# A change to a kernel

A Trainium2 kernel in raw Bass. Each change is traced through the code before it is run; then its result is given, and at the end why.

## The inputs

From the reference program:

~~~python
D_MODEL = 1024
BATCH = 1
SEQ = 512
DEPTH = 1
DEC_BATCH = 8
DEC_SEQ = 4
PAST_LEN = 2048
PAGE_SIZE = 128
HEAD_DIM = 64
RWKV_HEADS = D_MODEL // (2 * HEAD_DIM)
C_A = RWKV_HEADS * HEAD_DIM
R_DECAY = 32
R_ICLR = 32
R_GATE = 96
RW_IN = 3 * C_A + R_DECAY + R_ICLR + R_GATE
NSA_HEADS = D_MODEL // (2 * HEAD_DIM)
NSA_KV_HEADS = 2
NSA_GROUP = NSA_HEADS // NSA_KV_HEADS
C_B = NSA_HEADS * HEAD_DIM
KV_W = 2 * NSA_KV_HEADS * HEAD_DIM
CMP_LEN = 32
CMP_STRIDE = 16
CMP_RATIO = CMP_LEN // CMP_STRIDE
CMP_HIDDEN = HEAD_DIM
SEL_BLOCK = 64
N_SEL = 16
WINDOW = 512
Q_BLOCK = 64
OFF_Q = RW_IN
OFF_KVC = OFF_Q + C_B
OFF_KVS = OFF_KVC + KV_W
OFF_KVW = OFF_KVS + KV_W
OFF_NG = OFF_KVW + KV_W
OFF_MG = OFF_NG + 3 * NSA_HEADS
N_IN = OFF_MG + 2 * D_MODEL
N_GROUPS = 4
EXPERTS_PER_GROUP = 8
N_EXPERTS = N_GROUPS * EXPERTS_PER_GROUP
TOP_K = 2
D_EXPERT = D_MODEL // 2
MOE_BLOCK = 128
RMS_EPS = 1e-6
GN_EPS = 64e-5
NEG_INF = -1e30
FORCE_SCORE = 1e6
F32 = jnp.float32
~~~

The reference program's inputs, by name, type and shape:

~~~text
x_prompt: float32 [1, 512, 1024]
x_sample: float32 [8, 4, 1024]
cache_cmp_kv: float32 [1, 160, 128, 2, 2, 64]
cache_slc_kv: float32 [1, 160, 128, 2, 2, 64]
cache_win_kv: float32 [1, 8, 512, 2, 2, 64]
state_wkv: float32 [1, 8, 8, 64, 64]
state_shift: float32 [1, 8, 1696]
page_table: int32 [8, 16]
norm1: float32 [1, 1024]
w_in: float32 [1, 1024, 5048]
mu_shift: float32 [1, 1696]
w0: float32 [1, 512]
w_decay_up: float32 [1, 32, 512]
a0: float32 [1, 512]
w_iclr_up: float32 [1, 32, 512]
w_gate_up: float32 [1, 96, 512]
k_k: float32 [1, 512]
k_a: float32 [1, 512]
r_k: float32 [1, 8, 64]
ln_x_w: float32 [1, 512]
ln_x_b: float32 [1, 512]
q_norm: float32 [1, 64]
kc_norm: float32 [1, 64]
ks_norm: float32 [1, 64]
kw_norm: float32 [1, 64]
cmp_pe_k: float32 [1, 32, 64]
cmp_w1_k: float32 [1, 32, 64, 64]
cmp_b1_k: float32 [1, 64]
cmp_w2_k: float32 [1, 64, 64]
cmp_pe_v: float32 [1, 32, 64]
cmp_w1_v: float32 [1, 32, 64, 64]
cmp_b1_v: float32 [1, 64]
cmp_w2_v: float32 [1, 64, 64]
w_branch_a: float32 [1, 512, 1024]
w_branch_b: float32 [1, 512, 1024]
w_out: float32 [1, 1024, 1024]
norm2: float32 [1, 1024]
w_route_group: float32 [1, 1024, 4]
b_route_group: float32 [1, 4]
w_route_expert: float32 [1, 1024, 32]
b_route_expert: float32 [1, 32]
w_exp_gate: float32 [1, 32, 1024, 512]
w_exp_up: float32 [1, 32, 1024, 512]
w_exp_down: float32 [1, 32, 512, 1024]
~~~

## The kernel

This version passes the check below. Parts that the changes do not touch are left out, as marked.

~~~python
from contextlib import ExitStack
import concourse.bass as bass
from concourse import mybir
import numpy as np
F32 = mybir.dt.float32
F32R = mybir.dt.float32r
I32 = mybir.dt.int32
U32 = mybir.dt.uint32
ALU = mybir.AluOpType
ACT = mybir.ActivationFunctionType
AX_X = mybir.AxisListType.X
P = 128
D = 1024
KC = D // P
TPR, NB, TS = 512, 8, 4
TSM = NB * TS
T = TPR + TSM
TH = T // 2
HD = 64
RW_IN = 1696
CH = 64
NCH = TPR // CH + 1
TP = NCH * CH
LV = 5
# ... lines 25 to 29 left out
NE, CAP = 32, 64
# ... lines 31 to 36 left out
def shape_constants():
# ... lines 38 to 43 left out
    s, t = p[:, None] % CH, np.arange(CH)[None, :]
    for name, same in (("p", np.ones((P, CH), bool)), ("s", s // TS == t // TS)):
        c["gram_" + name] = np.concatenate([(s < t) & same, (s <= t) & same], 1)
        c["lvl0_" + name] = np.concatenate([(t < s) & (t // 2 == s // 2) & same, (s < t) & (t // 2 == s // 2) & same], 1)
    c["eye2"] = (s == t)
    lv = []
    for l in range(1, LV + 1):
        b = 2 ** l
        lv.append((s // (2 * b) == t // (2 * b)) & (s // b % 2 == 0) & (t // b % 2 == 1))
    c["levels"] = np.concatenate(lv, 1)
    tok = np.arange(T)
    start = np.where(tok < TPR, tok % CH == 0, tok % TS == 0)
    c["restart"] = np.repeat((~start)[None, :], P, 0)
    c["seq"] = ((p % CH)[:, None] // TS == np.arange(NB)[None, :])
# ... lines 58 to 61 left out
    nb = np.arange(TSM)
# ... lines 63 to 70 left out
    c["rowtok"] = np.concatenate([(p[:, None] < TSM) & (p[:, None] // TS == 4 * h + b4[None, :]) & (p[:, None] % TS == st[None, :]) for h in range(2)], 1)
# ... lines 72 to 94 left out
        self.eng, self.sem, self.n = eng, sem, 0
# ... lines 96 to 99 left out
def in_halves(ps):
    return ps.rearrange("p (b n) -> p b n", b=2)[:, :, 0:TH]
def two(ap):
    return ap.rearrange("p (b n) -> p b n", b=2)
def project_inputs(nc, io, PS, sem, cst, z):
    with ExitStack() as ctx:
        def t(name, shape, dt=F32):
            return ctx.enter_context(nc.sbuf_tensor(name, shape, dt))
# ... lines 108 to 122 left out
        for s, (kind, width) in enumerate(slabs):
            if kind == "T" and width == 512:
                units += [(s, "T", 128 * j, 128, 4 * s + j) for j in range(4)]
            elif kind == "T":
                units += [(s, "T", 0, 64, 12), (s, "T", 64, 96, 13)]
            else:
                units += [(s, kind, i, min(P, T - i * P), width) for i in range(5)]
# ... lines 130 to 146 left out
        with nc.Block() as block:
            @block.sync
            def _(sp):
                sp.dma_start(cst[:], io["consts"]).then_inc(cst_in, 16)
                for i in range(2):
                    cs = slice(i * KC // 2, (i + 1) * KC // 2)
# ... lines 153 to 165 left out
            def _(pool):
                nc.gpsimd.memset(z[:, 12:14, :], 0.0).then_inc(zeroed, 1)
                n_st = [0] * NEV
                for k, (s, kind, i, rows, width) in enumerate(tok_units):
                    e = k % NEV
                    pool.wait_ge(normed, k + 1)
                    r = slice(i * P, i * P + rows)
                    if kind == "q":
                        pool.dma_start(io["q_dram"][r, :], ev[0:rows, e, :]).then_inc(stored[e], 16)
                    elif kind == "kvcs":
# ... lines 176 to 181 left out
                    n_st[e] += 16 if kind == "q" else 32
# ... lines 183 to 187 left out
            def _(pe):
                pe.wait_ge(cst_in, 16)
                for c in range(KC):
                    pe.wait_ge(squared, c + 1)
                    o = slice(c * 128, c * 128 + 128)
                    nc.tensor.matmul(PS[:, 3072:3584], cst["ones"], sq[:, c, 0:512], start=(c == 0), stop=(c == KC - 1))
                    last = nc.tensor.matmul(PS[:, 3584:3584 + TSM], cst["ones"], sq[:, c, 512:T],
                                            start=(c == 0), stop=(c == KC - 1))
                last.then_inc(sumsq, 1)
                for i, (s, kind, a, m, b) in enumerate(units):
# ... lines 198 to 200 left out
                    if kind == "T":
# ... lines 202 to 218 left out
            def _(act):
# ... lines 220 to 229 left out
                for i, (s, kind, a, m, b) in enumerate(units):
                    if kind == "T":
                        if i % 2 == 0:
                            act.wait_ge(mm_done, i + 1)
                            nc.scalar.activation(two(z[0:m, b, 0:T]), unit_psum(i), ACT.Copy).then_inc(evac_act, 1)
# ... lines 235 to 239 left out
                    if kind == "kvwg":
                        nc.scalar.activation(gate[0:m, k % NEV, :], unit_psum(i)[:, 256:280], ACT.Sigmoid).then_inc(gated, 1)
                        nc.scalar.activation(ev[0:m, k % NEV, 0:256], unit_psum(i)[:, 0:256], ACT.Copy).then_inc(evac_act, 1)
                    else:
                        nc.scalar.activation(ev[0:m, k % NEV, :], unit_psum(i), ACT.Copy).then_inc(evac_act, 1)
# ... lines 245 to 248 left out
            def _(dve):
                link = Chain(dve, dchain)
                dve.wait_ge(sumsq, 1)
                link(nc.vector.tensor_scalar(rstd[:], PS[:, 3072:3072 + T], 1.0 / D, RMS_EPS, ALU.mult, ALU.add))
# ... lines 253 to 259 left out
                    nc.vector.scalar_tensor_tensor(out=hT[:, c, :], in0=xT[:, c, :], scalar=io["P"]("norm1", c),
                                                   in1=rstd[:], op0=ALU.mult, op1=ALU.mult).then_inc(h_ready, 1)
                dve.wait_ge(zeroed, 1)
                for i, (s, kind, a, m, b) in enumerate(units):
                    if kind == "T" and i % 2 == 1:
                        dve.wait_ge(mm_done, i + 1)
                        nc.vector.tensor_copy(two(z[0:m, b, 0:T]), unit_psum(i)).then_inc(evac_dve, 1)
                for k, (s, kind, i, m, width) in enumerate(tok_units):
                    nh, lo, g = {"q": (8, 0, 0), "kvcs": (2, 256, 1), "kvwg": (2, 0, 2)}[kind]
# ... lines 269 to 273 left out
                    link(nc.vector.tensor_scalar(ssh[0:m, 0:nh], ssh[0:m, 0:nh], 1.0 / HD, RMS_EPS, ALU.mult, ALU.add))
# ... lines 275 to 277 left out
                    link(nc.vector.tensor_tensor(v, v, ssh[0:m, 0:nh].unsqueeze(2).to_broadcast([m, nh, HD]), ALU.mult))
                    nc.vector.tensor_tensor(v, v, gains[0:m, g, :].unsqueeze(1).to_broadcast([m, nh, HD]),
                                            ALU.mult).then_inc(normed, 1)
def rwkv(nc, io, PS, sem, cst, z):
    Pm = io["P"]
    with ExitStack() as ctx:
        def t(name, shape, dt=F32):
            return ctx.enter_context(nc.sbuf_tensor(name, shape, dt))
# ... lines 286 to 291 left out
        AR = t("r_AR", [P, 4, 2, TP])
        BK = t("r_BK", [P, 4, 2, TP])
# ... lines 294 to 298 left out
        wgu = t("r_wgu", [96, 512])
        shift = t("r_shift", [P, 14, NB])
        wc = t("r_wc", [P, 4, NCH - 1 + NB])
# ... lines 302 to 311 stand in the diff
        S = t("r_S", [P, 4, HD])
        Yt = io["Yt"] = t("r_Y", [P, NCH, 4, HD])
        S0 = E3[:, :, 0:512].rearrange("p a (b i) -> p a b i", b=NB)
        SAT = t("r_SAT", [P, 4, 2, CH])
# ... lines 316 to 318 left out
        st1, st2 = t("r_st1", [P, NCH * 4]), t("r_st2", [P, NCH * 4])
        par_in, lora_w, s0_in = sem("r_par_in"), sem("r_lora_w"), sem("r_s0_in")
        mixed, lora_in, lora_mm = sem("r_mixed"), sem("r_lora_in"), sem("r_lora_mm")
        lora_out, kk2_ready, kk_mm, kk_used = sem("r_lora_out"), sem("r_kk2"), sem("r_kkmm"), sem("r_kkused")
# ... lines 323 to 329 stand in the diff
                                                   sem("r_sf_out"))
        gn_ready, back_mm, back_out, oa_ready, out_dma = (sem("r_gn"), sem("r_back_mm"), sem("r_back_out"),
                                                          sem("r_oa"), sem("r_out_dma"))
# ... lines 333 to 336 left out
        tok_mm = sem("r_tok_mm")
# ... lines 338 to 340 left out
        dchain, achain, s_init = sem("r_dchain"), sem("r_achain"), sem("r_s_init")
        def wide(k):
            return PS[:, (k % 4) * 1024:(k % 4) * 1024 + T]
        def mmT(k, m, lhsT, rhs):
            nc.tensor.matmul(wide(k)[0:m, 0:512], lhsT, rhs[:, 0:512], start=True, stop=True)
            return nc.tensor.matmul(wide(k)[0:m, 512:T], lhsT, rhs[:, 512:T], start=True, stop=True)
# ... lines 347 to 362 stand in the diff
                return ap.rearrange("p (n two b) -> p n two b", two=2, b=b)[:, :, odd, :]
            return ap.rearrange("p a (n two b) -> p a n two b", two=2, b=b)[:, :, :, odd, :]
        def packed(ap, l):
            b = 2 ** (l + 1)
            return ap.rearrange("p (n b) -> p n b", b=b) if len(ap.shape) == 2 else ap.rearrange("p a (n b) -> p a n b", b=b)
        def xl(l):
            return slice(l * CH, (l + 1) * CH)
        with nc.Block() as block:
            @block.sync
            def _(sp):
# ... lines 373 to 379 left out
                sp.wait_ge(s_out, NCH - 1)
# ... lines 381 to 397 left out
            def _(pool):
# ... lines 399 to 401 left out
                cs = slice(8, 12)
                shift_rows(G_, link, cs)
                mu = Pm("mu", 8, 4).unsqueeze(2).to_broadcast([P, 4, T])
                link(G_.tensor_tensor(zm[:, cs, 0:T], zm[:, cs, 0:T], mu, ALU.mult))
                link(G_.tensor_tensor(zm[:, cs, 0:T], zm[:, cs, 0:T], z[:, cs, 0:T], ALU.add))
                pool.sem_inc(v_mixed, 1)
                link(G_.memset(zm[:, :, T:TP], 0.0))
                for tile in (BK, AR):
# ... lines 410 to 412 left out
                link(G_.memset(SAT[:], 0.0))
                link(G_.memset(S[:], 0.0))
                pool.sem_inc(s_init, 1)
# ... lines 416 to 418 left out
                for at, end, n in ((0, TPR, CH), (TPR, T, TS)):
# ... lines 420 to 425 left out
            def _(dve):
                link = Chain(dve, dchain)
                V = nc.vector
                def bc(ap, shape):
                    return ap.to_broadcast(shape)
# ... lines 431 to 434 left out
                for cs in (slice(12, 14), slice(4, 8), slice(0, 4)):
                    shift_rows(V, link, cs)
                    for c in range(cs.start, cs.stop):
                        V.scalar_tensor_tensor(out=zm[:, c, 0:T], in0=zm[:, c, 0:T], scalar=Pm("mu", c), in1=z[:, c, 0:T],
                                               op0=ALU.mult, op1=ALU.add).then_inc(mix_done, 1)
# ... lines 440 to 449 left out
                for c in range(4):
                    link(V.tensor_tensor_scan(L[:, c, 0:T], cst["restart"], lw[:, c, 0:T], 0.0, ALU.mult, ALU.add))
# ... lines 452 to 462 left out
                for c in range(4):
                    link(V.tensor_scalar(a_[:, c, 0:T], a_[:, c, 0:T], 1.0, Pm("k_a", c), ALU.subtract, ALU.mult))
                    link(V.scalar_tensor_tensor(out=k_[:, c, 0:T], in0=a_[:, c, 0:T], scalar=1.0, in1=k_[:, c, 0:T],
                                                op0=ALU.add, op1=ALU.mult))
                dve.wait_ge(exps, 1)
                link(V.scalar_tensor_tensor(out=AR[:, :, 0, 0:T], in0=kk[:, :, 0:T], scalar=-1.0, in1=KD[:, :, 0:T],
                                            op0=ALU.mult, op1=ALU.mult))
                dve.wait_ge(exps, 2)
                link(V.tensor_tensor(AR[:, :, 1, 0:T], r_[:, :, 0:T], BD[:, :, 0:T], ALU.mult))
                dve.wait_ge(exps, 3)
                link(V.tensor_tensor(BK[:, :, 0, 0:T], kka[:, :, 0:T], E3[:, :, 0:T], ALU.mult))
                link(V.tensor_tensor(BK[:, :, 1, 0:T], k_[:, :, 0:T], E3[:, :, 0:T], ALU.mult))
# ... lines 475 to 482 left out
                for c in range(4):
                    dve.wait_ge(bonus_mm, c + 1)
                    link(V.tensor_tensor(a_[:, c, 0:T], wide(c), v_[:, c, 0:T], ALU.mult))
# ... lines 486 to 517 stand in the diff
                    link(V.reduce_sum(m, Yt[:, c], AX_X))
                    link(V.tensor_scalar(m, m, 1.0 / HD, None, ALU.mult))
# ... lines 520 to 540 stand in the diff
                    e = expd[pr % 2]
                    if pr >= 2:
                        dve.wait_ge(sf_mm, pr - 1)
                    V.tensor_tensor(e[:, 0], bc(U[:, pr, :].unsqueeze(1), [P, NB, HD]), seq, ALU.mult)
                    link(V.tensor_tensor(e[:, 1], bc(tok[(NCH - 1) % 2][:, 0, pr, :].unsqueeze(1), [P, NB, HD]), seq, ALU.mult))
                    dve.sem_inc(exp_out, 1)
                spread(0)
                link(V.tensor_tensor(S0, S0, bc(wc[:, :, 8:16].unsqueeze(3), [P, 4, NB, HD]), ALU.mult))
                for pr in range(4):
# ... lines 550 to 552 left out
                    V.tensor_tensor(S0[:, pr], S0[:, pr], PS[:, 512 * (pr % 2):512 * (pr % 2) + 512].rearrange(
                        "p (b i) -> p b i", b=NB), ALU.add).then_inc(sf_out, 1)
                center(NCH - 1)
                Yf = Yt[:].rearrange("p c a i -> p (c a) i")
                link(V.tensor_scalar(st2[:], st2[:], 1.0 / HD, GN_EPS, ALU.mult, ALU.add))
# ... lines 558 to 560 left out
                link(V.tensor_tensor(Yf, Yf, bc(st2[:].unsqueeze(2), [P, NCH * 4, HD]), ALU.mult))
                dve.sem_inc(gn_ready, 1)
                for pr in range(4):
                    dve.wait_ge(back_mm, pr + 1)
                    link(V.tensor_scalar(BD[:, pr, 0:T], PS[:, pr * 1024:pr * 1024 + T], Pm("ln_w", pr), Pm("ln_b", pr),
                                         ALU.mult, ALU.add))
                    link(V.tensor_tensor(BD[:, pr, 0:T], BD[:, pr, 0:T], a_[:, pr, 0:T], ALU.add))
                    V.tensor_tensor(BD[:, pr, 0:T], BD[:, pr, 0:T], g_[:, pr, 0:T], ALU.mult).then_inc(oa_ready, 1)
            @block.scalar
            def _(act):
# ... lines 571 to 578 left out
                for c in range(4):
# ... lines 580 to 584 left out
                    A(g_[:, c, 0:T], wide(3 * c + 2), ACT.Copy).then_inc(lora_out, 1)
# ... lines 586 to 593 left out
                A(lw[:, :, 0:T], lw[:, :, 0:T], ACT.Exp).then_inc(exps, 1)
                A(wc[:, :, 0:8], L[:, :, CH - 1:TPR:CH], ACT.Exp)
                A(wc[:, :, 8:16], L[:, :, TPR + TS - 1:T:TS], ACT.Exp).then_inc(exps, 1)
# ... lines 597 to 627 stand in the diff
            def _(pe):
                M = nc.tensor.matmul
                pe.wait_ge(lora_w, 32)
                pe.wait_ge(lora_in, 1)
                for c in range(4):
                    cs = slice(c * P, (c + 1) * P)
# ... lines 634 to 648 left out
                pe.wait_ge(s_init, 1)
                def grams(c):
                    ts = slice(c * CH, (c + 1) * CH)
                    if c == NCH - 1:
                        pe.wait_ge(s0_in, 16)
                        pe.wait_ge(g1_out, c)
                        for pr in range(4):
                            for b in range(NB):
                                for h in halves:
                                    s4 = slice(TPR + TS * b, TPR + TS * b + TS)
                                    last = M(psSAT[h, pr, :, TS * b:TS * b + TS], S0[h, pr, b, :], AR[h, pr, :, s4],
                                             start=True, stop=True)
                        last.then_inc(sat_mm, 1)
                        pe.wait_ge(sat_out, 1)
# ... lines 663 to 671 stand in the diff
                    if c:
                        pe.wait_ge(tok_out, c)
                    if k3 == 2 and c >= 1:
                        pe.wait_ge(s_out, c)
                    for pr in range(4):
                        for h in halves:
                            last = M(psTok[h, k3, pr], (v_, BD, KD)[k3][h, pr, c * CH:(c + 1) * CH],
# ... lines 679 to 705 stand in the diff
                        pe.wait_ge(s_out, min(c, NCH - 1))
                    for pr in range(4):
                        for h in halves:
                            if c < NCH - 1:
# ... lines 710 to 726 stand in the diff
                    for pr in range(4):
                        for h in halves:
                            if c < NCH - 1:
# ... lines 730 to 736 stand in the diff
                    tk = tok[c % 2]
# ... lines 738 to 768 stand in the diff
                    if pr >= 2:
                        pe.wait_ge(sf_out, pr - 1)
                    for h in halves:
                        o = 512 * (pr % 2)
                        M(PS[h, o:o + 512], tk[h, 1, pr], expd[pr % 2][h, 0], start=True, stop=False)
                        last = M(PS[h, o:o + 512], tk[h, 2, pr], expd[pr % 2][h, 1], start=False, stop=True)
# ... lines 775 to 777 left out
                for pr in range(4):
                    for c in range(NCH):
                        for h in halves:
                            o = pr * 1024 + c * CH
                            last = M(PS[h, o:o + CH], Yt[h, c, pr], cst["eye2"][h, :], start=True, stop=True)
# ... lines 783 to 791 left out
def compress(nc, io, PS, sem, cst, table, kcT_p, vc_p, kcT_s, vc_s):
    with ExitStack() as ctx:
        def t(name, shape, dt=F32):
            return ctx.enter_context(nc.sbuf_tensor(name, shape, dt))
# ... lines 796 to 815 left out
        half = (slice(0, HD), slice(HD, P))
# ... lines 817 to 821 left out
        with nc.Block() as block:
# ... lines 823 to 837 left out
            def _(pe):
                M = nc.tensor.matmul
# ... lines 840 to 899 left out
            def _(act):
# ... lines 901 to 907 left out
                for kv in range(2):
                    for a in range(2):
                        src = PS[:, 512 * kv + 16 * a:512 * kv + 16 * (a + NKC_P)].rearrange("p (n l) -> p l n", l=16)
                        last = A(cols[:, kv, 16 * a:16 * a + 16, 0:NKC_P], src, ACT.Copy)
# ... lines 912 to 931 left out
            def _(dve):
# ... lines 933 to 937 left out
                for kv, name in enumerate(("b1k", "b1v")):
                    link(V.tensor_tensor(bias[half[kv], 0:1], hidden_ps(0, 0)[half[kv], NKC_P:NKC_P + 1], io["P"](name)[half[kv]],
                                         ALU.add))
                dve.sem_inc(bias_out, 1)
                for r, (n, nb) in enumerate(ins):
# ... lines 943 to 946 left out
                    ps = PS[0:nk, 3072:3072 + nb * 256].rearrange("p (b k n) -> p b k n", b=nb, k=2)
                    link(V.tensor_copy(kraw[0:nk, 0:nb], ps))
# ... lines 949 to 955 left out
                    link(V.tensor_scalar(s, s, 1.0 / HD, RMS_EPS, ALU.mult, ALU.add))
# ... lines 957 to 959 left out
                    link(V.tensor_tensor(k, k, s3.unsqueeze(3).to_broadcast([nk, nb, 2, HD]), ALU.mult))
                    gb = gain[0:nk].unsqueeze(1).unsqueeze(1).to_broadcast([nk, nb, 2, HD])
# ... lines 962 to 977 left out
def prompt_attention(nc, io, PS, sem, cst, kcT_p, vc_p, table, kv, wkv):
    with ExitStack() as ctx:
        def t(name, shape, dt=F32):
            return ctx.enter_context(nc.sbuf_tensor(name, shape, dt))
# ... lines 982 to 995 left out
        half = (slice(0, HD), slice(HD, P))
# ... lines 997 to 1007 left out
        def psS(k):
# ... lines 1009 to 1016 left out
        with nc.Block() as block:
# ... lines 1018 to 1045 left out
            def _(pe):
                M, X = nc.tensor.matmul, nc.tensor.transpose
                pe.wait_ge(q_in, 128)
                for m in range(4):
                    for i in range(4):
                        last = X(PS[:, 512 * m + i * P:512 * m + i * P + P], qrow[:, i, m].rearrange("p g d -> p (g d)"),
# ... lines 1052 to 1054 left out
                for br in range(2):
                    for i in range(4):
                        last = X(PS[:, 2048 + 512 * br + i * P:2048 + 512 * br + i * P + P], krow[:, br, i], cst["ident"])
# ... lines 1058 to 1120 left out
            def _(dve):
# ... lines 1122 to 1151 left out
                def mask(k):
# ... lines 1153 to 1157 left out
                    V.reduce_max(mx[:, k % 3, :], psS(k)[:, :, 0:n], AX_X, negate=True).then_inc(masked, 1)
# ... lines 1159 to 1194 left out
            def _(act):
                A = nc.scalar.activation
                for m in (0, 2):
                    act.wait_ge(tr_mm, m + 1)
                    A(qT[:, m, :], PS[:, 512 * m:512 * m + 512], ACT.Copy, scale=0.125).then_inc(tr_out, 1)
                act.wait_ge(tr_mm, 5)
                A(kT[:, 0, :], PS[:, 2048:2560], ACT.Copy).then_inc(tr_out, 1)
# ... lines 1202 to 1221 left out
                def compressed_turned(i):
                    act.wait_ge(cT_mm, i + 1)
                    A(pcT[0:NKC_P, i].rearrange("p g m q -> p (g m q)"), PS[0:NKC_P, 3072:4096], ACT.Copy).then_inc(cT_out, 1)
                def output(i):
                    act.wait_ge(o_mm, i + 1)
                    A(obT[:, :, i * P:i * P + P], psO(i).rearrange("p (m q) -> p m q", m=4), ACT.Copy).then_inc(o_out, 1)
# ... lines 1228 to 1237 left out
def sample_attention(nc, io, PS, sem, cst, kcT_s, vc_s, table, kv_first, wkv):
    with ExitStack() as ctx:
        def t(name, shape, dt=F32):
            return ctx.enter_context(nc.sbuf_tensor(name, shape, dt))
# ... lines 1242 to 1271 left out
        with nc.Block() as block:
# ... lines 1273 to 1291 left out
            def _(pe):
                M, X = nc.tensor.matmul, nc.tensor.transpose
# ... lines 1294 to 1301 left out
                for hf in range(2):
# ... lines 1303 to 1329 left out
                    X(PS[0:NKC_S, MISC:MISC + P], Ec[:, 0:NKC_S], cst["ident"]).then_inc(pc_mm, 1)
# ... lines 1331 to 1366 left out
                    X(PS[0:HD, MISC + 256:MISC + 384], o64[:], cst["ident"]).then_inc(back_mm, 1)
# ... lines 1368 to 1459 left out
def merge_and_route(nc, io, PS, sem, cst, wk, x1, first, second):
    with ExitStack() as ctx:
        def t(name, shape, dt=F32, c=ctx):
            return c.enter_context(nc.sbuf_tensor(name, shape, dt))
# ... lines 1464 to 1502 left out
        with nc.Block() as block:
# ... lines 1504 to 1552 left out
            def _(pe):
                M = nc.tensor.matmul
# ... lines 1555 to 1614 left out
            def _(act):
# ... lines 1616 to 1623 left out
                for i in range(6):
# ... lines 1625 to 1633 left out
                    if i:
                        j = i - 1
                        act.wait_ge(h2T_mm, j + 1)
                        A(h2T[:, :, j * P:j * P + rows[j]],
                          PS[:, 2048:3072].rearrange("p (c t) -> p c t", c=KC)[:, :, 0:rows[j]], ACT.Copy).then_inc(h2T_out, 1)
# ... lines 1639 to 1642 left out
            def _(dve):
# ... lines 1644 to 1648 left out
                for u in range(2 * KC):
                    j, n = u // 2, u % 2
                    dve.wait_ge(sig_out, u + 1)
                    ps = PS[:, 2048 * n + 1024:2048 * n + 2048].rearrange("p (k t) -> p k t", k=2)[:, :, 0:TH]
                    link(V.tensor_tensor(sg[:, n], sg[:, n], ps, ALU.mult))
                    V.tensor_tensor(mT[:, j, n * TH:n * TH + TH], sg[:, n, 0], sg[:, n, 1], ALU.add).then_inc(merged, 1)
                dve.wait_ge(small_in, 16 * 8)
                for i in range(5):
                    for hf in range(2):
# ... lines 1658 to 1660 left out
                        V.tensor_tensor(xs, xs, PS[0:rows[i], 512 * (n % 4):512 * (n % 4) + 512], ALU.add).then_inc(x1_ready, 1)
# ... lines 1662 to 1704 left out
                steps = -(-T // CAP) - 1
# ... lines 1706 to 1738 left out
def experts(nc, io, PS, sem, cst, first, second):
    with ExitStack() as ctx:
        def t(name, shape, dt=F32):
            return ctx.enter_context(nc.sbuf_tensor(name, shape, dt))
# ... lines 1743 to 1758 left out
        x_mm, x_out, gu_mm, silu_out = sem("e_x_mm"), sem("e_x_out"), sem("e_gu_mm"), sem("e_silu_out")
# ... lines 1760 to 1762 left out
        psX = PS[:, 0:512].rearrange("p (c t) -> p c t", c=KC)
        psG, psU = PS[top, 512:1024], PS[low, 1024:1536]
# ... lines 1765 to 1775 left out
        with nc.Block() as block:
# ... lines 1777 to 1793 left out
            def _(pool):
# ... lines 1795 to 1806 left out
                for n in range(2):
                    pool.wait_ge(x_mm, n + 1)
                    gather(n, toks[:, n + NX:n + NX + 1])
                for n in range(NE):
                    ahead = n + 2 + NX
                    if ahead < NE:
                        pool.wait_ge(x_mm, n + 3)
# ... lines 1814 to 1831 left out
            def _(pe):
                M, X = nc.tensor.matmul, nc.tensor.transpose
                def rows_in(n, i, arrivals):
                    pe.wait_ge(x_in[i], arrivals)
                    pe.wait_ge(x_out, n)
# ... lines 1837 to 1839 left out
                    last.then_inc(x_mm, 1)
                def gate_up(n, b, s, arrivals):
                    pe.wait_ge(x_out, n + 1)
# ... lines 1843 to 1887 left out
            def _(act):
                A = nc.scalar.activation
                def rows_out(n, b):
                    act.wait_ge(x_mm, n + 1)
                    A(xs[:, b], psX, ACT.Copy).then_inc(x_out, 1)
                def silu(n, b):
                    act.wait_ge(gu_mm, 2 * n + 2)
                    A(g[:, b, :], psG, ACT.Silu).then_inc(silu_out, 1)
                def y_high(n, b):
                    act.wait_ge(y_mm, 2 * n + 2)
                    A(ye[:, b, DE:D], psY[1], ACT.Copy).then_inc(y_out, 1)
# ... lines 1899 to 1918 left out
            def _(dve):
                V = nc.vector
                def product(n, b):
                    dve.wait_ge(silu_out, n + 1)
                    V.tensor_tensor(g[:, b, :], g[:, b, :], psU, ALU.mult).then_inc(h_out, 1)
# ... lines 1924 to 1946 left out
def combine(nc, io, PS, sem, wk, x1):
    with ExitStack() as ctx:
# ... lines 1949 to 1951 left out
        with nc.Block() as block:
# ... lines 1953 to 1962 left out
            def _(dve):
                for i in range(5):
                    r = rows[i]
                    dve.wait_ge(y_in[i], 16)
                    for k in range(2):
                        nc.vector.scalar_tensor_tensor(out=x1[0:r, i, :], in0=y2[0:r, i, k, :], scalar=wk[0:r, i, k:k + 1],
                                                       in1=x1[0:r, i, :], op0=ALU.mult, op1=ALU.add).then_inc(done, 1)
# ... lines 1970 to 1974 left out
            def sem(name):
                own.append(nc.alloc_semaphore(name))
                return own[-1]
# ... lines 1978 to 1980 left out
        PS = ctx.enter_context(nc.psum_tensor("PS", [P, 4096], F32))
        cst_t = ctx.enter_context(nc.sbuf_tensor("cst", [P, CONSTS.shape[1]], F32))
# ... lines 1983 to 1989 left out
        cst = Consts()
# ... lines 1991 to 2112 left out
~~~

## The check

Each version is built for the chip and then run in the instruction-level simulator with its race detector on. The run must end, and the outputs must be finite and agree with the reference within bounds. A version can fail by a data race, a semaphore race, a deadlock, NaN or inf, wrong values, a read of memory that it has not written, or a refusal by the build. The simulator fills memory that was never written with NaN and refuses most reads of bytes that still belong to an earlier tile.

## Change 1, to the kernel above

~~~diff
--- before.py
+++ after.py
@@ -302,10 +302,13 @@
         spare = z[:, 0:4, :].rearrange("p a s -> p (a s)")
         tok = [t("r_tok", [P, 3, 4, CH])[:],
                spare[:, 0:768].rearrange("p (k a s) -> p k a s", k=3, a=4)]
-        G = [t("r_G", [P, 2, 4, 2, CH])[:], spare[:, 768:1792].rearrange("p (k a b s) -> p k a b s", k=2, a=4, b=2)]
-        TB = [t("r_TB", [P, 4, 2, CH])[:],
-              spare[:, 1792:2304].rearrange("p (a b s) -> p a b s", a=4, b=2)]
-        NT = t("r_NT", [P, 4, LV, CH])
+        spare2 = z[:, 8:14, :].rearrange("p a s -> p (a s)")
+        G = [t("r_G", [P, 2, 4, 2, CH])[:]] + [ap.rearrange("p (k a b s) -> p k a b s", k=2, a=4, b=2)
+                                               for ap in (spare[:, 768:1792], spare2[:, 0:1024])]
+        TB = [t("r_TB", [P, 4, 2, CH])[:]] + [ap.rearrange("p (a b s) -> p a b s", a=4, b=2)
+                                              for ap in (spare[:, 1792:2304], spare2[:, 1024:1536])]
+        NT = [t("r_NT", [P, 4, LV, CH])[:],
+              spare2[:, 1536:1536 + 4 * LV * CH].rearrange("p (a l s) -> p a l s", a=4, l=LV)]
         X = sp2
         U0 = t("r_U0", [P, 4, CH])
         U = t("r_U", [P, 4, CH])
@@ -323,7 +326,9 @@
         L_ready, exps, ops_ready, e3_free = sem("r_L"), sem("r_exps"), sem("r_ops"), sem("r_e3free")
         bonus_in, bonus_mm, bonus_out = sem("r_bonus_in"), sem("r_bonus_mm"), sem("r_bonus_out")
         gram, gram_out, tok_out = sem("r_gram"), sem("r_gram_out"), sem("r_tok_out")
-        x_mm, x_out, t_mm, t_out = sem("r_x_mm"), sem("r_x_out"), sem("r_t_mm"), sem("r_t_out")
+        x_mm, x_out = (sem("r_xa_mm"), sem("r_xb_mm")), (sem("r_xa_out"), sem("r_xb_out"))
+        t_mm, t_out = (sem("r_ta_mm"), sem("r_tb_mm")), (sem("r_ta_out"), sem("r_tb_out"))
+        nt_out = sem("r_nt_out")
         u0_mm, u0_out, u_mm, u_out = sem("r_u0_mm"), sem("r_u0_out"), sem("r_u_mm"), sem("r_u_out")
         y_mm, y_out, s_mm, s_out = sem("r_y_mm"), sem("r_y_out"), sem("r_s_mm"), sem("r_s_out")
         sat_mm, sat_out, exp_out, sf_mm, sf_out = (sem("r_sat_mm"), sem("r_sat_out"), sem("r_exp_out"), sem("r_sf_mm"),
@@ -347,16 +352,23 @@
         halves = (slice(0, 64), slice(64, 128))
         psG = PS[:, 0:1024].rearrange("p (k a b s) -> p k a b s", k=2, a=4, b=2)
         psN = PS[:, 1024:1280].rearrange("p (a s) -> p a s", a=4)
-        psX = PS[:, 1280:1408].rearrange("p (a s) -> p a s", a=4)
-        psTok = PS[:, 1536:2304].rearrange("p (k a s) -> p k a s", k=3, a=4)
-        psS = PS[:, 2304:2560].rearrange("p (a s) -> p a s", a=4)
-        psT = PS[:, 2560:2816].rearrange("p (a b s) -> p a b s", a=4, b=2)
+        psT = [PS[:, o:o + 256].rearrange("p (a b s) -> p a b s", a=4, b=2) for o in (1024, 1536)]
+        psX = [PS[:, o:o + 128].rearrange("p (a s) -> p a s", a=4) for o in (1280, 1792)]
+        psTok = PS[:, 2048:2816].rearrange("p (k a s) -> p k a s", k=3, a=4)
+        psS = PS[:, 2816:3072].rearrange("p (a s) -> p a s", a=4)
         psU0 = PS[:, 3072:3328].rearrange("p (a s) -> p a s", a=4)
         psU = PS[:, 3328:3584].rearrange("p (a s) -> p a s", a=4)
         psY = PS[:, 3584:3840].rearrange("p (a s) -> p a s", a=4)
         psSAT = PS[:, 0:512].rearrange("p (a b s) -> p a b s", a=4, b=2)
         def levels(c):
             return LV if c < NCH - 1 else 1
+        EARLY = 2
+        def late(l):
+            return int(l >= EARLY)
+        def steps(c, l):
+            return (LV - EARLY) * c + l - EARLY + 1 if late(l) else EARLY * c + l + 1
+        def last_step(c):
+            return levels(c) - 1
         def parity(ap, l, odd):
             b = 2 ** (l + 1)
             if len(ap.shape) == 2:
@@ -486,32 +498,35 @@
                 dve.sem_inc(bonus_out, 1)
                 link(V.memset(X[:, :, 0:LV * CH], 0.0))
                 dve.sem_inc(x_zeroed, 1)
-                def masks(c):
+                def inverse_masks(c):
                     kind = "s" if c == NCH - 1 else "p"
-                    g, tb = G[c % 2], TB[c % 2]
+                    g, tb, nt = G[c % 3], TB[c % 3], NT[c % 2]
                     dve.wait_ge(gram, c + 1)
                     mG = bc(cst["gram_" + kind].rearrange("p (b s) -> p b s", b=2).unsqueeze(1), [P, 4, 2, CH])
                     m0 = cst["lvl0_" + kind].rearrange("p (b s) -> p b s", b=2)
                     link(V.tensor_tensor(g[:, 0], psG[:, 0], mG, ALU.mult))
-                    mL = cst["levels"].rearrange("p (l s) -> p l s", l=LV)
-                    n = levels(c)
-                    V.tensor_tensor(NT[:, :, 0:n], bc(g[:, 0, :, 0, :].unsqueeze(2), [P, 4, n, CH]),
-                                    bc(mL[:, 0:n].unsqueeze(1), [P, 4, n, CH]), ALU.mult)
+                    V.tensor_tensor(nt[:, :, 0], g[:, 0, :, 0, :], bc(cst["levels"][:, 0:CH].unsqueeze(1), [P, 4, CH]), ALU.mult)
                     V.tensor_tensor(tb[:, :, 0, :], psN, bc(m0[:, 0:1, :], [P, 4, CH]), ALU.mult)
                     link(V.tensor_tensor(tb[:, :, 1, :], g[:, 0, :, 0, :], bc(m0[:, 1:2, :], [P, 4, CH]), ALU.mult))
                     tb8 = tb.rearrange("p a b s -> p (a b) s")
-                    link(V.tensor_tensor(tb8, tb8, bc(cst["eye2"].unsqueeze(1), [P, 8, CH]), ALU.add))
-                    dve.sem_inc(gram_out, 1)
+                    V.tensor_tensor(tb8, tb8, bc(cst["eye2"].unsqueeze(1), [P, 8, CH]), ALU.add).then_inc(gram_out, 1)
+                def value_masks(c):
+                    kind = "s" if c == NCH - 1 else "p"
+                    g, n = G[c % 3], levels(c)
+                    mG = bc(cst["gram_" + kind].rearrange("p (b s) -> p b s", b=2).unsqueeze(1), [P, 4, 2, CH])
                     V.tensor_tensor(g[:, 1], psG[:, 1], mG, ALU.mult).then_inc(g1_out, 1)
+                    if n > 1:
+                        mL = cst["levels"].rearrange("p (l s) -> p l s", l=LV)
+                        V.tensor_tensor(NT[c % 2][:, :, 1:n], bc(g[:, 0, :, 0, :].unsqueeze(2), [P, 4, n - 1, CH]),
+                                        bc(mL[:, 1:n].unsqueeze(1), [P, 4, n - 1, CH]), ALU.mult).then_inc(nt_out, 1)
                 def level(c, l):
-                    tb = TB[c % 2]
-                    dve.wait_ge(t_mm, c * LV + l + 1)
+                    tb, ps = TB[c % 3], psT[late(l)]
+                    dve.wait_ge(t_mm[late(l)], steps(c, l))
                     if l < LV - 1:
                         o = parity(tb[:, :, 0], l, 0)
-                        V.tensor_tensor(o, o, packed(psT[:, :, 0], l), ALU.add)
+                        V.tensor_tensor(o, o, packed(ps[:, :, 0], l), ALU.add)
                     o = parity(tb[:, :, 1], l, 1)
-                    V.tensor_tensor(o, o, packed(psT[:, :, 1], l), ALU.add).then_inc(t_out, 1)
-                    dve.wait_ge(t_out, c * LV + l + 1)
+                    V.tensor_tensor(o, o, packed(ps[:, :, 1], l), ALU.add).then_inc(t_out[late(l)], 1)
                 def center(c):
                     dve.wait_ge(y_out, c + 1)
                     m = st1[:, 4 * c:4 * c + 4]
@@ -520,21 +535,32 @@
                     link(V.tensor_tensor(Yt[:, c], Yt[:, c], bc(m.unsqueeze(2), [P, 4, HD]), ALU.subtract))
                     link(V.tensor_tensor(ysq[:], Yt[:, c], Yt[:, c], ALU.mult))
                     link(V.reduce_sum(st2[:, 4 * c:4 * c + 4], ysq[:], AX_X))
-                for c in range(-1, NCH - 1):
-                    masks(c + 1)
+                for c in range(-2, NCH - 1):
+                    early, middle = c + 2, c + 1
+                    if early < NCH:
+                        inverse_masks(early)
+                    if 0 <= middle < NCH - 1:
+                        level(middle, 2)
+                    if early < NCH:
+                        value_masks(early)
                     if c >= 0:
                         dve.wait_ge(y_mm, c + 1)
                         link(V.tensor_tensor(S[:], S[:], bc(wc[:, :, c:c + 1], [P, 4, HD]), ALU.mult))
-                    level(c + 1, 0)
+                    if early < NCH:
+                        level(early, 0)
                     if c >= 0:
                         dve.wait_ge(s_mm, c + 1)
                         V.tensor_tensor(S[:], S[:], psS, ALU.add).then_inc(s_out, 1)
+                    if 0 <= middle < NCH - 1:
+                        level(middle, 3)
+                    if c >= 0:
+                        center(c)
+                    if early < NCH - 1:
+                        level(early, 1)
+                    if 0 <= middle < NCH - 1:
+                        level(middle, 4)
+                    if c >= 0:
                         dve.wait_ge(s_out, c + 1)
-                    for l in range(1, levels(c + 1)):
-                        level(c + 1, l)
-                        if l == 1 and c >= 0:
-                            center(c)
-                center(NCH - 2)
                 dve.wait_ge(u_out, NCH)
                 seq = bc(cst["seq"].unsqueeze(2), [P, NB, HD])
                 def spread(pr):
@@ -597,31 +623,37 @@
                 act.wait_ge(ops_ready, 1)
                 act.wait_ge(x_zeroed, 1)
                 def level(c, l):
-                    act.wait_ge(x_mm, c * LV + l + 1)
-                    A(parity(X[:, :, xl(l)], l, 0), packed(psX, l), ACT.Copy).then_inc(x_out, 1)
-                for c in range(-1, NCH):
-                    if c < NCH - 1:
-                        if c + 1 == NCH - 1:
-                            act.wait_ge(s_init, 1)
-                            act.wait_ge(sat_mm, 1)
-                            A(SAT[:, :, :, 0:TSM], psSAT[:, :, :, 0:TSM], ACT.Copy).then_inc(sat_out, 1)
+                    k = late(l)
+                    act.wait_ge(x_mm[k], steps(c, l))
+                    A(parity(X[:, :, xl(l)], l, 0), packed(psX[k], l), ACT.Copy).then_inc(x_out[k], 1)
+                for c in range(-2, NCH):
+                    early, middle = c + 2, c + 1
+                    if early == NCH - 1:
+                        act.wait_ge(s_init, 1)
+                        act.wait_ge(sat_mm, 1)
+                        A(SAT[:, :, :, 0:TSM], psSAT[:, :, :, 0:TSM], ACT.Copy).then_inc(sat_out, 1)
                     if c >= 0:
                         act.wait_ge(u0_mm, c + 1)
                         A(U0[:], psU0, ACT.Copy).then_inc(u0_out, 1)
+                    if 0 <= middle < NCH - 1:
+                        level(middle, 2)
+                    if c >= 0:
                         act.wait_ge(u_mm, c + 1)
-                        if c:
-                            act.wait_ge(s_mm, c)
                         A(U[:], psU, ACT.Copy).then_inc(u_out, 1)
-                    if c < NCH - 1:
-                        level(c + 1, 0)
+                    if early < NCH:
+                        level(early, 0)
                     if c >= 0:
                         act.wait_ge(y_mm, c + 1)
                         A(Yt[:, c], psY, ACT.Copy).then_inc(y_out, 1)
-                    if c < NCH - 1:
-                        for l in range(1, levels(c + 1)):
-                            level(c + 1, l)
-                        act.wait_ge(tok_mm, 3 * (c + 2))
-                        A(tok[(c + 1) % 2], psTok, ACT.Copy).then_inc(tok_out, 1)
+                    if 0 <= middle < NCH - 1:
+                        level(middle, 3)
+                    if early < NCH - 1:
+                        level(early, 1)
+                    if 0 <= middle < NCH - 1:
+                        level(middle, 4)
+                    if 0 <= middle < NCH:
+                        act.wait_ge(tok_mm, 3 * (middle + 1))
+                        A(tok[middle % 2], psTok, ACT.Copy).then_inc(tok_out, 1)
                 act.wait_ge(root_in, 5)
                 A(st2[:], st2[:], ACT.Sqrt).then_inc(root_out, 1)
             @block.tensor
@@ -663,9 +695,10 @@
                     if c:
                         pe.wait_ge(g1_out, c)
                     for pr in range(4):
+                        for k2 in range(2):
+                            for h in halves:
+                                M(psG[h, k2, pr], BK[h, pr, k2, ts], AR[h, pr, :, ts], start=True, stop=True)
                         for h in halves:
-                            for k2 in range(2):
-                                M(psG[h, k2, pr], BK[h, pr, k2, ts], AR[h, pr, :, ts], start=True, stop=True)
                             last = M(psN[h, pr], AR[h, pr, 0, ts], BK[h, pr, 0, ts], start=True, stop=True)
                     last.then_inc(gram, 1)
                 def token_major(c, k3):
@@ -679,27 +712,30 @@
                                      cst["eye2"][h, :], start=True, stop=True)
                     last.then_inc(tok_mm, 1)
                 def level_x(c, l):
-                    pe.wait_ge(gram_out, c + 1)
-                    if l:
-                        pe.wait_ge(t_out, c * LV + l)
+                    if l == 0:
+                        pe.wait_ge(gram_out, c + 1)
+                    else:
+                        pe.wait_ge(t_out[late(l - 1)], steps(c, l - 1))
+                        pe.wait_ge(nt_out, c + 1)
                     for pr in range(4):
                         for h in halves:
-                            last = M(packed(psX[h, pr], l), NT[h, pr, l], parity(TB[c % 2][h, pr, 0], l, 0),
+                            last = M(packed(psX[late(l)][h, pr], l), NT[c % 2][h, pr, l], parity(TB[c % 3][h, pr, 0], l, 0),
                                      start=True, stop=True)
-                    last.then_inc(x_mm, 1)
+                    last.then_inc(x_mm[late(l)], 1)
                 def level_t(c, l):
-                    pe.wait_ge(x_out, c * LV + l + 1)
+                    pe.wait_ge(x_out[late(l)], steps(c, l))
+                    ps = psT[late(l)]
                     for pr in range(4):
+                        if l < LV - 1:
+                            for h in halves:
+                                M(packed(ps[h, pr, 0], l), TB[c % 3][h, pr, 1], parity(X[h, pr, xl(l)], l, 0),
+                                  start=True, stop=True)
                         for h in halves:
-                            if l < LV - 1:
-                                M(packed(psT[h, pr, 0], l), TB[c % 2][h, pr, 1], parity(X[h, pr, xl(l)], l, 0),
-                                  start=True, stop=True)
-                            last = M(packed(psT[h, pr, 1], l), X[h, pr, xl(l)], parity(TB[c % 2][h, pr, 1], l, 1),
+                            last = M(packed(ps[h, pr, 1], l), X[h, pr, xl(l)], parity(TB[c % 3][h, pr, 1], l, 1),
                                      start=True, stop=True)
-                    last.then_inc(t_mm, 1)
-                def solve(c):
-                    g, tk, ts = G[c % 2], tok[c % 2], slice(c * CH, (c + 1) * CH)
-                    pe.wait_ge(t_out, c * LV + levels(c))
+                    last.then_inc(t_mm[late(l)], 1)
+                def solve_right(c):
+                    g, tk, ts = G[c % 3], tok[c % 2], slice(c * CH, (c + 1) * CH)
                     pe.wait_ge(tok_out, c + 1)
                     pe.wait_ge(g1_out, c + 1)
                     if c:
@@ -710,17 +746,19 @@
                                 M(psU0[h, pr], AR[h, pr, 0, ts], S[h, pr], start=True, stop=False)
                             else:
                                 M(psU0[h, pr], SAT[h, pr, 0], cst["eye2"][h, :], start=True, stop=False)
+                        for h in halves:
                             last = M(psU0[h, pr], g[h, 1, pr, 0], tk[h, 0, pr], start=False, stop=True)
                     last.then_inc(u0_mm, 1)
-                    if c < NCH - 1:
-                        token_major(c + 1, 0)
+                def solve(c):
+                    l = last_step(c)
+                    pe.wait_ge(t_out[late(l)], steps(c, l))
                     pe.wait_ge(u0_out, c + 1)
                     for pr in range(4):
                         for h in halves:
-                            last = M(psU[h, pr], TB[c % 2][h, pr, 1], U0[h, pr], start=True, stop=True)
+                            last = M(psU[h, pr], TB[c % 3][h, pr, 1], U0[h, pr], start=True, stop=True)
                     last.then_inc(u_mm, 1)
                 def outputs(c):
-                    g, tk, ts = G[c % 2], tok[c % 2], slice(c * CH, (c + 1) * CH)
+                    g, tk, ts = G[c % 3], tok[c % 2], slice(c * CH, (c + 1) * CH)
                     pe.wait_ge(u_out, c + 1)
                     if c:
                         pe.wait_ge(y_out, c)
@@ -730,7 +768,9 @@
                                 M(psY[h, pr], AR[h, pr, 1, ts], S[h, pr], start=True, stop=False)
                             else:
                                 M(psY[h, pr], SAT[h, pr, 1], cst["eye2"][h, :], start=True, stop=False)
+                        for h in halves:
                             M(psY[h, pr], g[h, 1, pr, 1], tk[h, 0, pr], start=False, stop=False)
+                        for h in halves:
                             last = M(psY[h, pr], g[h, 0, pr, 1], U[h, pr], start=False, stop=True)
                     last.then_inc(y_mm, 1)
                 def state(c):
@@ -738,31 +778,48 @@
                     for pr in range(4):
                         for h in halves:
                             M(psS[h, pr], tk[h, 1, pr], U[h, pr], start=True, stop=False)
+                        for h in halves:
                             last = M(psS[h, pr], tk[h, 2, pr], tk[h, 0, pr], start=False, stop=True)
                     last.then_inc(s_mm, 1)
-                for c in range(-1, NCH):
-                    if c < NCH - 1:
-                        grams(c + 1)
+                for c in range(-2, NCH):
+                    early, middle = c + 2, c + 1
+                    inverse = 0 <= middle < NCH - 1
+                    if early < NCH:
+                        grams(early)
+                    if c >= 0:
+                        solve_right(c)
+                    if inverse:
+                        level_x(middle, 2)
+                    if 0 <= middle < NCH:
+                        token_major(middle, 0)
                     if c >= 0:
                         solve(c)
-                    if c < NCH - 1:
-                        level_x(c + 1, 0)
+                    if inverse:
+                        level_t(middle, 2)
+                    if early < NCH:
+                        level_x(early, 0)
                     if c >= 0:
                         outputs(c)
-                    if c < NCH - 1:
-                        level_t(c + 1, 0)
-                        if c >= 0:
-                            state(c)
-                        n = levels(c + 1)
-                        for l in range(1, n):
-                            level_x(c + 1, l)
-                            level_t(c + 1, l)
-                            if l < 3:
-                                token_major(c + 1, l)
-                            elif l == 3 and c < 0:
-                                token_major(c + 1, 0)
-                        for k3 in range(n, 3):
-                            token_major(c + 1, k3)
+                    if inverse:
+                        level_x(middle, 3)
+                    if early < NCH:
+                        level_t(early, 0)
+                    if 0 <= c < NCH - 1:
+                        state(c)
+                    if inverse:
+                        level_t(middle, 3)
+                    if early < NCH - 1:
+                        level_x(early, 1)
+                    if 0 <= middle < NCH:
+                        token_major(middle, 1)
+                    if inverse:
+                        level_x(middle, 4)
+                    if early < NCH - 1:
+                        level_t(early, 1)
+                    if 0 <= middle < NCH:
+                        token_major(middle, 2)
+                    if inverse:
+                        level_t(middle, 4)
                 tk = tok[(NCH - 1) % 2]
                 for pr in range(4):
                     pe.wait_ge(exp_out, pr + 1)
~~~

### Trace

1. Hunks in order.
 - Buffers: G and TB become three-deep and NT two-deep. The extra slots lie in `spare2 = z[:, 8:14, :]`.
 - Semaphores: `x_mm, x_out, t_mm, t_out` split into early/late pairs, and `nt_out` is new.
 - PSUM: psT[0] is 1024:1280 and psX[0] 1280:1408. psT[1] is 1536:1792 and psX[1] 1792:1920. psTok moves to 2048:2816 and psS to 2816:3072. psN stays at 1024:1280.
 - Helpers: `late`, `steps` and `last_step` are added.
 - DVE: masks split into `inverse_masks` and `value_masks`, and the `wait_ge(t_out, ...)` in `level` goes. The loop runs from c = -2.
 - ACT: same pipeline, and the `s_mm` wait before the U copy goes.
 - PE: matmul order by halves, `solve_right` split from `solve`, loop from -2.

2. Space and shapes. TP = 9·64 = 576, so spare2 holds 6·576 = 3456 columns if z has that width; spare already uses 4·576 = 2304 exactly. Demand is 1536 + 4·5·64 = 2816, which fits. The three pieces 0:1024, 1024:1536 and 1536:2816 are disjoint. The new r_NT allocation has its old size, so SBUF does not grow.

3. Do the spare2 bytes still have readers? z rows 8:12 are read, among others, by Pool in `in1` of the v mix, rows 12:14 by DVE. DVE first writes slot NT[1] in `inverse_masks(1)` and G[2], TB[2] in `inverse_masks(2)`. DVE's own reads are long past. Pool signals `v_mixed`; its waiter is in left-out lines, but DVE's bonus product, which comes after `bonus_mm`, reads v_ and so needs mixed v. No fault is visible here.

4. Semaphore counts. EARLY = 2. For l = 0, 1 `steps` gives 2c+1, 2c+2; for l = 2..4 it gives 3c+1..3c+3. Chunk 8 has only l = 0, count 17, and early semaphores reach 16 after chunk 7. On PE the early order is (0,0), (0,1), (1,0), ..., the late order (0,2), (0,3), (0,4), (1,2), and so on. ACT and DVE follow the same orders. Each semaphore has one incrementing engine, and the counts agree.

5. Deadlock? Trip c = 0 on PE: grams(2) needs g1_out 2 (DVE trip -1). solve_right(0) needs tok_out 1, at the end of ACT trip -1. level_x(1,2) needs t_out[0] 4 and nt_out 2, both from trip -1. solve(0) needs t_out[1] 3 and u0_out 1. ACT does U0, level(1,2), U, level(2,0), Y in that order, and PE issues the matching matmuls in the same order. DVE's level(1,2) needs level_t(1,2), which follows solve(0), which ACT's U0 feeds. At c = 6, grams(8) waits sat_out 1, and ACT's SAT copy comes first in that trip. No cycle appears.

6. Banks of 512 fp32 columns. psG and psSAT use banks 0 and 1. Bank 2 holds psN, psT[0] and psX[0]; psN and psT[0] are the very same columns 1024:1280. Bank 3 holds psT[1] and psX[1]. Bank 4 holds psTok k = 0, 1; bank 5 holds psTok k = 2 and psS. Bank 6 holds psU0 and psU, bank 7 psY.

7. Bank 5. token_major(middle, 2) has `if k3 == 2 and c >= 1: pe.wait_ge(s_out, c)`, so DVE's psS read for chunk middle-1 is done. In the other direction, state(c) comes after solve_right(c), which waited `tok_out, c + 1`, so ACT's psTok read is done. This bank is ordered.

8. Bank 2 inside one chunk. DVE reads psN in `inverse_masks`, then posts gram_out. level_x(c,0) waits gram_out c+1 before writing psX[0], and level_t(c,0) waits x_out. level_x(c,1) waits t_out[0]. Within one chunk the aliasing of psN and psT[0] is therefore safe.

9. Bank 2 across chunks: what orders grams(e+1) writing psN after DVE's level(e,1) reading psT[0]? Run the first trips.
 - PE, c = -2: grams(0), level_x(0,0), level_t(0,0), level_x(0,1), level_t(0,1). The token_major calls are skipped because middle is -1. level_t(0,1) writes psT[0] and raises t_mm[0] to 2.
 - PE, c = -1: its first call is grams(1). The full body is printed; the only wait for chunk 1 is `if c: pe.wait_ge(g1_out, c)`, that is g1_out ≥ 1. It then writes psG and `M(psN[h, pr], ...)`, columns 1024:1280.
 - DVE, c = -2: inverse_masks(0), value_masks(0) (g1_out 1), level(0,0), level(0,1). The last waits `t_mm[0]` ≥ 2, then reads psT[0] and posts t_out[0] = 2.

 g1_out reaches 1 two DVE calls before level(0,1), so it says nothing about that read. The first PE wait that covers it is in level_x(0,2), `pe.wait_ge(t_out[late(l - 1)], steps(c, l - 1))` = 2, which PE reaches only after grams(1). No other wait stands between level_t(0,1) and grams(1).

10. Could another path order them? ACT's x_out[0] 2 was awaited before level_t(0,1), so it precedes the read. PE queue order covers PE's own two writes only; the Trainium skill's overview says engines run in parallel and meet only through semaphores. So psN is overwritten while the level-1 correction may still be unread. It is the same address as well as the same bank, and the skill's PSUM page says a TensorE write beside a VectorE read of one bank and quadrant raises a collision and can return wrong data.

11. A middle trip, in case later trips add a wait. In PE trip c = 2, after level_t(4,1) come token_major(3,2) with s_out 3 and level_t(3,4) with x_out[1]. s_out 3 is posted before DVE's level(4,1), and x_out is ACT's. grams(5) then waits g1_out 5, from value_masks(4), also before level(4,1). The gap repeats for every chunk up to grams(8).

12. Bank 3 across chunks. level_x(1,2) at c = 0 writes psX[1]. It waits t_out[0] 4, posted by DVE's level(1,1), which runs just before level(0,4) reads psT[1]. The wait t_out[1] 3 stands in solve(0), later on PE. solve_right(0) waits tok_out, from ACT. So the same bank can again be written and read at once, at disjoint columns; a second, lesser gap.

13. Other dropped waits. The removed DVE self-wait on t_out is covered between levels: the next level's t_mm comes from PE work that itself waited t_out. Reuse of NT[c % 2] by inverse_masks(c) follows DVE's level(c-2,4), whose t_mm is later than level_x(c-2,4). ACT's U copy still follows u_mm, and the previous U readers precede that on PE's in-order queue. These close.

14. Weighing. Counts, space and liveness hold. The unordered pair of step 9 exists on every schedule from the second PE trip: PE writes psN over psT[0] columns while DVE's level(0,1) read has no wait tying it down. The bank 3 pair of step 12 comes later. The race detector should report the first pair before any value is compared, so the forecast is a data race in PSUM.

Verdict before the run: it fails with a data race (chance of passing: 4 in 100).

### Result

The version failed with a data race.

~~~text
PsumBankConflict: PSUM bank conflict (core 0): DVE READ(PS) and the earlier PE WRITE(PS) both use PSUM bank 2, partitions 0-31, and nothing orders them: the earlier instruction is PE instruction #477 and engine DVE is only synchronized with PE instructions through #472.
Prior Instruction I-1956 :  PE Matmult out=[dt.float32@PS_set+1024:[[4096, 64], [1, 64]]] in=[dt.float32@r_BK_set+64:[[4608, 64], [1, 64]], dt.float32@r_AR_set+64:[[4608, 64], [1, 64]]] start_tensor_calc=True stop_tensor_calc=True tile_size=(64, 64) tile_position=(0, 0) 
Current Instruction I-1200 : DVE TensorTensor wait:S[r_ta_mm]>=2 out=[dt.float32@r_TB_set:[[512, 128], [128, 4], [8, 8], [1, 4]]] in=[dt.float32@r_TB_set:[[512, 128], [128, 4], [8, 8], [1, 4]], dt.float32@PS_set+1024:[[4096, 128], [64, 4], [1, 32]]] op=AluOpType.add 
~~~

## Trying a fix

Step 9 found it: PE #477 (I-1956) is grams(1)'s psN write at PS+1024, and I-1200 is DVE's level(0,1) read after r_ta_mm>=2, both in bank 2. The patch waits for that read, and closes step 12's bank 3 gap too.

~~~diff
--- before.py
+++ after.py
@@ -695,4 +695,5 @@
                     if c:
                         pe.wait_ge(g1_out, c)
+                        pe.wait_ge(t_out[0], steps(c - 1, EARLY - 1))
                     for pr in range(4):
                         for k2 in range(2):
@@ -718,4 +719,6 @@
                         pe.wait_ge(t_out[late(l - 1)], steps(c, l - 1))
                         pe.wait_ge(nt_out, c + 1)
+                        if l == EARLY and c:
+                            pe.wait_ge(t_out[1], steps(c - 1, LV - 1))
                     for pr in range(4):
                         for h in halves:
~~~

The waits are for 2c on t_out[0] and 3c on t_out[1], so each bank's last DVE read of chunk c-1 precedes PE's next write. Both posts need only PE work of the previous trip, so no cycle is added. Nothing is allocated. The remaining risk is a fault hidden behind the first, most likely where spare2 or a three-deep G slot meets a left-out user. Chance of passing: 82 in 100.

The patched version passed the check.

The pass confirms that the bank 2 pair is ordered. The patch cures it, but gives up the overlap of the chunk's `psG` matmuls in banks 0 and 1 with `level(c-1,1)`; only the `psN` matmuls need the wait. As they stand inside the loop over `pr`, a wait before the first of them would free only the `psG` matmuls of `pr` = 0; freeing all of them takes a loop of its own for `psN`, after the `psG` loop, with the wait between the two. The bank 3 wait was never run alone, so its need is not proven by a run. The patched version was not run on a chip.

## Why change 1 failed

The deciding rule is the message's bank rule, and the Trainium skill's PSUM page states it too: a TensorE write beside a VectorE read of one bank and quadrant raises a collision and mostly spoils the read. On silicon the read can come back wrong when the two overlap, and also when the write simply comes first, since `psN` and `psT[0]` are the same columns; neither was run there.

Before the change `psT` stood at 2560:2816, in bank 5, while `psN` was in bank 2, so no `psT` read shared a bank with a `psN` write.

The trace in hindsight. The forecast was right, by the cause the message names. Step 9 decided it: "g1_out reaches 1 two DVE calls before level(0,1)" recounts correctly.

Step 3 rests on left-out lines for the mixed-v signal. The patched version's pass brings no fault there to light.

The bank 3 gap of step 12 is not in the message, but the code bears it out: `level_x(1, 2)` waits t_out[0] 4, posted before `level(0,4)`. The patched version closes it with `pe.wait_ge(t_out[1], steps(c - 1, LV - 1))`, which is 3 for c = 1.

To carry over. When a pipelining change places a PSUM buffer in a bank or columns that another buffer uses, find, for each access there, what orders it against every other engine's accesses to the same bank and quadrant, reads and writes alike and in both directions. For a TensorE write after a VectorE or ScalarE read, the increment waited for must come from that read or from work ordered after it, not from an earlier instruction of the reader.
